# A change to a kernel

A Trainium2 kernel in Tile for eight cores. Each change is traced through the code before it is run; then its result is given, and at the end why.

## The inputs

From the reference program:

~~~python
D_MODEL = 1024
BATCH = 1
SEQ = 512
DEPTH = 1
D_MIX = D_MODEL
D_ATTN = D_MIX // 2
D_LRU = D_MIX - D_ATTN
HEAD_DIM = 64
N_ATTN_HEADS = D_ATTN // HEAD_DIM
N_LRU_BLOCKS = 8
LRU_BLOCK = D_LRU // N_LRU_BLOCKS
CONV_WIDTH = 4
LRU_C = 8.0
Q_BLOCK = 128
N_GROUPS = 4
EXPERTS_PER_GROUP = 4
N_EXPERTS = N_GROUPS * EXPERTS_PER_GROUP
TOP_K_IN_GROUP = 2
D_EXPERT = D_MODEL // 2
LN_EPS = 1e-5
RMS_EPS = 1e-6
NEG_INF = -1e30
DEEPNORM_ALPHA = (2.0 * DEPTH) ** 0.25
DEEPNORM_BETA = (8.0 * DEPTH) ** -0.25
D_IN = 3 * D_ATTN + N_ATTN_HEADS + 2 * D_LRU
kernel_name = "fox_rglru_hmoe_adaln_deepnorm_block"
_first_inputs = setup_float32
_narrow_inputs = setup_float32
~~~

The reference program's inputs, by name, type and shape, before any split over the cores:

~~~text
x: bfloat16 [1, 512, 1024]
c: bfloat16 [1, 1024]
w_ada: bfloat16 [1, 1024, 6144]
b_ada: bfloat16 [1, 6144]
w_in: bfloat16 [1, 1024, 2568]
b_f: bfloat16 [1, 8]
conv_w: bfloat16 [1, 4, 512]
conv_b: bfloat16 [1, 512]
w_rg: bfloat16 [1, 8, 64, 64]
b_rg: bfloat16 [1, 512]
w_ig: bfloat16 [1, 8, 64, 64]
b_ig: bfloat16 [1, 512]
lru_lambda: bfloat16 [1, 512]
g_attn: bfloat16 [1, 512]
g_lru: bfloat16 [1, 512]
w_out: bfloat16 [1, 1024, 1024]
ln1_g: bfloat16 [1, 1024]
ln1_b: bfloat16 [1, 1024]
w_grp: bfloat16 [1, 1024, 4]
b_grp: bfloat16 [1, 4]
w_exp: bfloat16 [1, 1024, 16]
b_exp: bfloat16 [1, 16]
w_e_gate: bfloat16 [1, 16, 1024, 512]
w_e_up: bfloat16 [1, 16, 1024, 512]
w_e_down: bfloat16 [1, 16, 512, 1024]
ln2_g: bfloat16 [1, 1024]
ln2_b: bfloat16 [1, 1024]
~~~

## The kernel

This version passes the check below. Parts that the changes do not touch are left out, as marked.

~~~python
import concourse.bass as bass
import concourse.tile as tile
from concourse import mybir
AF = mybir.ActivationFunctionType
OP = mybir.AluOpType
AX = mybir.AxisListType
F32 = mybir.dt.float32
BF = mybir.dt.bfloat16
ALPHA = 2.0 ** 0.25
EPS_Y = 1e-5 / 2.0 ** 0.5
C8 = ("core_a", "core_b", "hbm")
GROUPS = [list(range(8))]
def input_shard_spec():
    return {
        "c": (None, C8),
        "w_ada": (None, C8, None),
        "b_f": (None, C8),
        "conv_w": (None, None, C8),
        "conv_b": (None, C8),
        "w_rg": (None, C8, None, None),
        "b_rg": (None, C8),
        "w_ig": (None, C8, None, None),
# ... lines 23 to 30 left out
def kernel(tc, ins, outs):
# ... lines 32 to 34 left out
    V, S, G, T = nc.vector, nc.scalar, nc.gpsimd, nc.tensor
    E = mybir.EngineType
    NS = 7
# ... lines 38 to 42 left out
    ):
        cnt = [0]
        def t(shape, dt=F32, name=None, pool=sb, tag=None):
            cnt[0] += 1
            name = name or f"t{cnt[0]}"
            return pool.tile(shape, dt, name=name, tag=tag or name)
        def pf(name):
            return psp.tile([128, 512], F32, name=name, tag="ps")
        def pb(name):
            return psp.tile([128, 1024], BF, name=name, tag="ps")
        L = slice(64, 128)
        modr = t([128, 8, 16], F32, "modr")
        modr2 = t([32, 1024], BF, "modr2")
# ... lines 56 to 58 left out
        xTa = t([128, 8, NS * 128], BF, "xTa")
# ... lines 60 to 66 left out
        wada = t([128, 2048], BF, "wada")
# ... lines 68 to 75 left out
        row1 = t([1, 128], F32, "row1")
        V.memset(row1[:], 1.0)
        epsr = t([1, 2, 2], F32, "epsr")
# ... lines 79 to 84 left out
        S.activation(out=dum2[:], in_=dum[:], func=AF.Silu)
        identf = t([128, 128], F32, "identf")
        G.memset(identf[:], 1.0)
        G.affine_select(out=identf[:], in_=identf[:], pattern=[[-1, 128]], compare_op=OP.is_equal, fill=0.0, base=0, channel_multiplier=1)
        def small(name, shape, sl, src):
            tl = t(shape, BF, name)
            G.dma_start(out=tl[sl], in_=src)
            return tl
        def col64(name, key):
            return small(name, [128, 1], L, ins[key].rearrange("o (p k) -> p (o k)", k=1))
        lam = col64("lam", "lru_lambda")
# ... lines 96 to 102 left out
        ident = t([128, 128], BF, "ident")
        V.tensor_copy(out=ident[:], in_=identf[:])
        bada2 = t([128, 1024], BF, "bada2")
        V.memset(bada2[:], 0.0)
        J = t([128, 2, 64], F32, "J")
        V.tensor_scalar(out=J[:, 0], in0=identf[:, 0:64], scalar1=0.5, scalar2=None, op0=OP.mult)
        V.scalar_tensor_tensor(out=J[:, 0], in0=identf[:, 64:128], scalar=0.5, in1=J[:, 0], op0=OP.mult, op1=OP.add)
        V.tensor_copy(out=J[:, 1], in_=J[:, 0])
        JQ = t([128, 4, 32], F32, "JQ")
        f32_ = t([128, 32], F32, "f32_")
        V.tensor_reduce(out=f32_[:], in_=identf[:].rearrange("p (q c) -> p c q", c=32), axis=AX.X, op=OP.add)
        V.tensor_scalar(out=JQ[:], in0=f32_[:].unsqueeze(1).to_broadcast([128, 4, 32]), scalar1=0.25, scalar2=None, op0=OP.mult)
        f16 = t([128, 16], F32, "f16")
        V.tensor_reduce(out=f16[:], in_=identf[:].rearrange("p (r i) -> p i r", i=16), axis=AX.X, op=OP.add)
        E32 = t([128, 2, 16], BF, "E32")
        V.tensor_copy(out=E32[:], in_=f16[:].unsqueeze(1).to_broadcast([128, 2, 16]))
        ER = t([128, 8, 2, 16], BF, "ER")
# ... lines 120 to 122 left out
        V.tensor_reduce(out=f4[:], in_=identf[0:32, 0:32].rearrange("p (r v) -> p v r", v=4), axis=AX.X, op=OP.add)
        sel = t([32, 2, 128], BF, "sel")
# ... lines 125 to 132 left out
        on128 = t([128, 128], BF, "on128")
        V.memset(on128[:], 1.0)
        with tc.collective(replica_groups=GROUPS,
                           shared_outs=[modr[:], modr2[:], mixr[:], uc[:], cba[:], xTa[:], xres[:], ya[:], og[:]], sems=24) as cc:
            sem = cc.sems
            def exchange(k, dst, src, repeat=None, rearrange=None):
                return cc.remote_dma_broadcast_einops(dst, src, remote_sem=sem[k], repeat=repeat, rearrange=rearrange)
            def arrive(k, n, dst):
                cc.wait_inc(sem[k], n, acquire=[dst])
            scc = t([128, 1], BF, "scc")
# ... lines 143 to 161 left out
            for i in range(4):
                nc.sync.dma_start(out=wb[i][:], in_=ins["w_ada"][0, :, 2048 + i * 1024:3072 + i * 1024])
            nc.sync.dma_start(out=bada2[0:128:32, :], in_=ins["b_ada"][0, 2048:6144].rearrange("(i f) -> i f", i=4))
            wo = t([128, 8, 1024], BF, "wo")
            nc.sync.dma_start(out=wo[0:64], in_=ins["w_out"][0, 0:512].rearrange("(r p) n -> p r n", p=64))
            nc.sync.dma_start(out=wo[64:128], in_=ins["w_out"][0, 512:1024].rearrange("(r p) n -> p r n", p=64))
            xo = t([128, 512], BF, "xo")
            for h in range(2):
                for a in range(4):
                    p0 = h * 64 + a * 16
                    nc.sync.dma_start(out=xo[p0:p0 + 16, :],
                                      in_=ins["x"][0, bass.ds(pid * 16 + a * 128, 16), h * 512:(h + 1) * 512])
            def rowb(name, key, n, nq):
                w = 1024 // nq
                tl = t([nq * n, w], BF, name)
                for h in range(nq):
                    nc.sync.dma_start(out=tl[h * n:(h + 1) * n, :],
                                      in_=ins[key][0:1, h * w:(h + 1) * w].to_broadcast([n, w]))
                return tl
# ... lines 181 to 190 left out
            wd = t([128, 8, 1024], BF, "wd")
            def load_gu(g):
                for u, key in enumerate(("w_e_gate", "w_e_up")):
                    nc.sync.dma_start(out=wgu[:, g, u * 4:u * 4 + 4],
                                      in_=ins[key][0, g * 4:g * 4 + 4].rearrange("e (p r) n -> p e r n", r=8))
            load_gu(0)
            def warm(n):
                pw = pf("pw")
                for _ in range(n):
                    T.matmul(pw[:], lhsT=ident[:], rhs=wada[:, 0:512], start=True, stop=True)
            warm(9)
            xnT = t([128, 8, 512], BF, "xnT")
            st = t([128, 4, 2, 6], F32, "st")
            mv = t([128, 4, 2], F32, "mv")
            rs = t([128, 4], F32, "rs")
            def xstats(i):
                for h in range(2):
                    V.bn_stats(out=st[:, i, h, :], in_=xt[i][:, h * 512:(h + 1) * 512])
                V.bn_aggr(out=mv[:, i, :], in_=st[:, i])
                V.tensor_scalar(out=rs[:, i:i + 1], in0=mv[:, i, 1:2], scalar1=1e-5, scalar2=None, op0=OP.add)
                G.tensor_tensor(out=rs[:, i:i + 1], in0=rs[:, i:i + 1], in1=nhalf[:, 0:1], op=OP.pow)
            def xtr(i):
                xn = t([128, 1024], BF, f"xn{i}", tag=("tr", "ty")[i % 2])
                V.tensor_scalar(out=xn[:], in0=xt[i][:], scalar1=mv[:, i, 0:1], scalar2=rs[:, i:i + 1], op0=OP.subtract, op1=OP.mult)
                pT = pb("pT")
                for k in range(8):
                    T.transpose(pT[:, k * 128:(k + 1) * 128], xn[:, k * 128:(k + 1) * 128], ident[:])
                if i != 3:
                    warm(2)
                (V.tensor_copy if i == 3 else S.copy)(out=xnT[:, :, i * 128:(i + 1) * 128], in_=pT[:].rearrange("p (k n) -> p k n", k=8))
            def xstats_act(i):
                a1 = t([128, 4], F32, "a1")
                jk = t([128, 1024], BF, "jk", tag="gt_f")
                S.activation(out=jk[:], in_=xt[i][:], func=AF.Identity, accum_out=a1[:, 0:1])
                V.tensor_scalar(out=a1[:, 1:2], in0=a1[:, 0:1], scalar1=-1.0 / 1024, scalar2=None, op0=OP.mult)
                V.tensor_scalar(out=mv[:, i, 0:1], in0=a1[:, 0:1], scalar1=1.0 / 1024, scalar2=None, op0=OP.mult)
                S.activation(out=jk[:], in_=xt[i][:], func=AF.Square, bias=a1[:, 1:2], accum_out=a1[:, 2:3])
                return a1
# ... lines 229 to 257 left out
            UO = UOx[:, 1:513]
# ... lines 259 to 280 left out
            for hh in range(2):
# ... lines 282 to 285 left out
                V.scalar_tensor_tensor(out=bada2[:, hh * 512:(hh + 1) * 512], in0=bada2[:, hh * 512:(hh + 1) * 512], scalar=0.125,
                                       in1=psR[:], op0=OP.mult, op1=OP.add)
            n1 = exchange(1, modr2[:], bada2[0:128:32, :], repeat="R i f -> S (R i) f")
            G.memset(wd[:, 0, 0:2], 0.0)
            nc.sync.dma_start(out=wd[:], in_=ins["w_e_down"][0].rearrange("(q e) k n -> (e k) q n", e=2))
            load_gu(1)
            arrive(1, n1, modr2[:])
            psB = pf("psB")
            for k in range(8):
                T.matmul(psB[:, 64:129], lhsT=shb[:, k:k + 1].to_broadcast([128, 128]), rhs=win[:, k, 256:321], start=(k == 0), stop=(k == 7))
# ... lines 296 to 338 left out
            V.tensor_scalar(out=kT[:], in0=p2[0:64, :], scalar1=bq[0:64, 1:2], scalar2=None, op0=OP.add)
            S.activation(out=gl[L], in_=p2[L, :], func=AF.Gelu_apprx_tanh, bias=bq[L, 1:2])
            S.activation(out=ti[L], in_=pi[L, :], func=AF.Tanh, scale=0.5, bias=hb[L, 1:2])
            S.activation(out=aa[L], in_=tr[L], func=AF.Exp, scale=spc[L, 1:2], bias=spc[L, 1:2])
            iot = t([128, NS * 128], mybir.dt.float16, "iot")
            G.iota(iot[:], pattern=[[1, NS * 128]], base=0, channel_multiplier=0, allow_small_or_imprecise_dtypes=True)
            T4 = t([128, 4], F32, "T4")
            G.iota(T4[:], pattern=[[128, 4]], base=0, channel_multiplier=0, allow_small_or_imprecise_dtypes=True)
# ... lines 347 to 355 left out
            V.memset(nb[:], 0.0)
            def rowall(v, name, evict, tag):
                r_ = t([128, 1024], BF, name, tag=tag)
                for h in range(2):
                    p = pf("pm")
                    T.matmul(p[:], lhsT=sel[:, v, :], rhs=modr2[:, h * 512:(h + 1) * 512], start=True, stop=True)
                    if evict is V:
                        V.tensor_scalar(out=r_[:, h * 512:(h + 1) * 512], in0=p[:], scalar1=1.0, scalar2=1.0 / ALPHA, op0=OP.add, op1=OP.mult)
                    else:
                        S.activation(out=r_[:, h * 512:(h + 1) * 512], in_=p[:], func=AF.Copy, scale=1.0 / ALPHA, bias=1.0 / ALPHA)
                return r_
            def rowown(v, name, add, tag):
                p = pf("pm")
                for h in range(2):
                    T.matmul(p[:], lhsT=selh[:, v, h, :], rhs=modr2[:, h * 512:(h + 1) * 512], start=(h == 0), stop=(h == 1))
                r_ = t([128, 512], F32, name, tag=tag)
                S.activation(out=r_[:], in_=p[:], func=AF.Copy, bias=add)
                return r_
            nms, pls = [], []
            def att_qk(i):
                n = (i + 1) * 128
                pl = pf("pl")
                T.matmul(pl[:, 0:n], lhsT=qT[:, i * 128:n], rhs=kT[:, 0:n], start=True, stop=False, skip_group_check=True)
                T.matmul(pl[:, i * 128:n], lhsT=ident[:], rhs=mask[:], start=False, stop=False, skip_group_check=True)
                for j in range(i + 1):
                    for z in range(2):
                        T.matmul(pl[:, j * 128:n], lhsT=spb[:, z, j:j + 1].to_broadcast([128, 128]), rhs=UO[:, 0:n - j * 128],
                                 start=False, stop=(j == i and z == 1), skip_group_check=True)
                pls.append(pl)
            def att_max(i):
                n = (i + 1) * 128
                nm = t([128, 4], F32, f"nm{i}")
                V.tensor_reduce(out=nm[:, 0:1], in_=pls[i][:, 0:n], axis=AX.X, op=OP.max)
                V.tensor_scalar(out=nm[:, 1:2], in0=nm[:, 0:1], scalar1=-1.0, scalar2=None, op0=OP.mult)
                nms.append(nm)
            pes = t([128, 4, 512], BF, "pes", tag="wp")
            def att_exp(i):
                n = (i + 1) * 128
                S.activation(out=pes[:, i, 0:n], in_=pls[i][:, 0:n], func=AF.Exp, bias=nms[i][:, 1:2], accum_out=nms[i][:, 2:3])
            pTs = t([128, 4, 512], BF, "pTs", tag="wada")
            po = []
            mix = t([128, 4, 66], F32, "mix")
            mixb = mix[:].bitcast(BF)
            def att_tr(i):
                n = (i + 1) * 128
                pt = pb("pt")
                for j in range(i + 1):
                    T.transpose(pt[:, j * 128:(j + 1) * 128], pes[:, i, j * 128:(j + 1) * 128], ident[:])
                V.tensor_copy(out=pTs[:, 0:i + 1, i * 128:n], in_=pt[:, 0:n].rearrange("p (j q) -> p j q", q=128))
                V.reciprocal(out=nms[i][:, 3:4], in_=nms[i][:, 2:3])
            def att_pv(i):
                n = (i + 1) * 128
                for j in range(i + 1):
                    T.matmul(po[0][:, i * 64:(i + 1) * 64], lhsT=pTs[:, j, i * 128:n], rhs=vb[:, j, :], start=(j == 0), stop=(j == i))
                junk = t([128, 64], BF, "junk", pool=wk)
                S.activation(out=junk[:], in_=po[0][:, i * 64:(i + 1) * 64], func=AF.Square, scale=nms[i][:, 3:4], accum_out=mix[:, i, 64:65])
                V.scalar_tensor_tensor(out=mixb[:, i, 0:64], in0=po[0][:, i * 64:(i + 1) * 64], scalar=nms[i][:, 3:4], in1=gB[:, 0:64], op0=OP.mult, op1=OP.mult)
            for i in range(4):
                att_qk(i)
            att_max(0)
            att_max(1)
            a2 = t([128, 512], F32, "a2", tag="tr")
            V.tensor_mul(out=a2[L], in0=aa[L], in1=aa[L])
            V.scalar_tensor_tensor(out=a2[L], in0=a2[L], scalar=1.0, in1=ty[L], op0=OP.add, op1=OP.mult)
            att_exp(0)
            att_exp(1)
            att_max(2)
            att_exp(2)
            att_max(3)
            att_exp(3)
            V.scalar_tensor_tensor(out=ti[L], in0=ti[L], scalar=1.0, in1=xcb[L], op0=OP.add, op1=OP.mult)
            sq = t([128, 512], F32, "sq", tag="ty")
            S.activation(out=sq[L], in_=a2[L], func=AF.Sqrt, scale=0.25)
            po.append(pf("po"))
            att_tr(0)
            att_tr(1)
            gt1 = rowall(0, "gt1", V, "x0")
            for r in range(5):
                G.tensor_tensor(out=wo[:, r, :], in0=wo[:, r, :], in1=gt1[:], op=OP.mult)
            V.tensor_mul(out=ti[L], in0=ti[L], in1=sq[L])
            V.tensor_tensor_scan(out=hs[L], data0=aa[L], data1=ti[L], initial=0.0, op0=OP.mult, op1=OP.add)
            att_pv(0)
            att_pv(1)
            att_tr(2)
            lo = t([128, 512], BF, "lo", tag="xcb")
            V.tensor_mul(out=lo[L], in0=hs[L], in1=gl[L])
            plo = pb("plo")
            att_tr(3)
            att_pv(2)
            for a in range(4):
                T.transpose(plo[:, a * 64:(a + 1) * 64], lo[L, a * 128:(a + 1) * 128], ident[L, 64:128])
            plv = plo[:, 0:256].rearrange("p (a n) -> p a n", a=4)
            V.tensor_tensor(out=mixb[:, :, 64:128], in0=plv, in1=gB[:, 64:128].unsqueeze(1).to_broadcast([128, 4, 64]), op=OP.mult)
            for a in range(4):
                junk = t([128, 64], BF, "junk", pool=wk)
                S.activation(out=junk[:], in_=plv[:, a], func=AF.Square, accum_out=mix[:, a, 65:66])
            att_pv(3)
            n2 = exchange(2, mixr[:], mix[:].rearrange("p a n -> p (a n)"), rearrange="R (S i) f -> S (R i) f")
            G.memset(wgu[:, 2, 0, 0, 0:2], 0.0)
            load_gu(2)
            load_gu(3)
            l2g, l2b = rowb("l2g", "ln2_g", 32, 4), rowb("l2b", "ln2_b", 32, 4)
            arrive(2, n2, mixr[:])
            shf = rowown(0, "shf", 0.0, "x1")
            sc1f = rowown(1, "sc1f", 1.0, "x2")
            gtf = rowall(1, "gtf", V, "x3")
            py = pf("py")
            T.matmul(py[:], lhsT=ident[:], rhs=xo[:], start=True, stop=False, skip_group_check=True)
            for r in range(5, 8):
                V.tensor_tensor(out=wo[:, r, :], in0=wo[:, r, :], in1=gt1[:], op=OP.mult)
            G.tensor_copy(out=wr[:, :, 0:4], in_=wrg_[:])
            G.tensor_copy(out=wr[:, :, 4:20], in_=wre_[:])
# ... lines 468 to 471 left out
            D = t([128, 2, 4, 16], F32, "D")
# ... lines 473 to 490 left out
            for r in range(8):
                for h in range(2):
                    T.matmul(py[64 * h:64 * h + 64, :], lhsT=mixs[:, r].rearrange("p a i -> p (a i)"), rhs=wo[:, r, h * 512:(h + 1) * 512],
                             start=False, stop=(r == 7), skip_group_check=True)
            def norm_a(src):
                s6 = t([128, 6], F32, "s6", pool=wk)
                V.bn_stats(out=s6[:], in_=src)
                m2 = t([128, 3], F32, "m2", pool=wk)
                V.bn_aggr(out=m2[:, 0:2], in_=s6[:])
                return m2
            def norm_pairs(src, e_, gain, bias, o, view=None):
                m2 = norm_a(src)
                pj = pf("pj")
# ... lines 504 to 534 left out
            lgt = t([64, 20], F32, "lgt")
            V.tensor_add(out=lgt[:], in0=prt[0:64, 0:20], in1=br[:])
            sm = t([64, 8], F32, "sm")
            V.tensor_reduce(out=sm[:, 0:1], in_=lgt[:, 0:4], axis=AX.X, op=OP.max)
            V.tensor_scalar(out=sm[:, 1:2], in0=sm[:, 0:1], scalar1=-1.0, scalar2=None, op0=OP.mult)
            eg = t([64, 4], F32, "eg")
            S.activation(out=eg[:], in_=lgt[:, 0:4], func=AF.Exp, bias=sm[:, 1:2], accum_out=sm[:, 2:3])
            eq = t([64, 4], F32, "eq")
            V.tensor_scalar(out=eq[:], in0=lgt[:, 0:4], scalar1=sm[:, 0:1], scalar2=None, op0=OP.is_ge)
            run = t([64, 5], F32, "run")
            V.memset(run[:], 0.0)
            V.tensor_tensor_scan(out=run[:, 1:5], data0=eq[:], data1=eq[:], initial=0.0, op0=OP.max, op1=OP.max)
            rt = t([64, 8], BF, "rt")
            oh = t([64, 4], F32, "oh")
            V.tensor_sub(out=oh[:], in0=run[:, 1:5], in1=run[:, 0:4])
            V.tensor_copy(out=rt[:, 4:8], in_=oh[:])
            le = t([64, 4, 4], F32, "le")
            V.tensor_tensor(out=le[:], in0=lgt[:, 4:20].rearrange("p (g e) -> p e g", g=4),
                            in1=oh[:].unsqueeze(1).to_broadcast([64, 4, 4]), op=OP.mult)
            l8 = t([64, 8], F32, "l8")
            V.memset(l8[:], -1e30)
            V.tensor_reduce(out=l8[:, 0:4], in_=le[:], axis=AX.X, op=OP.add)
            top = t([64, 8], F32, "top")
            V.max(out=top[:], in_=l8[:])
            V.tensor_scalar(out=sm[:, 3:4], in0=top[:, 0:1], scalar1=-1.0, scalar2=None, op0=OP.mult)
            ex = t([64, 4], F32, "ex")
            S.activation(out=ex[:], in_=l8[:, 0:4], func=AF.Exp, bias=sm[:, 3:4])
            S.activation(out=sm[:, 4:5], in_=top[:, 1:2], func=AF.Exp, bias=sm[:, 3:4])
            S.activation(out=dum2[:], in_=dum[:], func=AF.Silu)
            V.tensor_scalar(out=sm[:, 4:5], in0=sm[:, 4:5], scalar1=1.0, scalar2=sm[:, 2:3], op0=OP.add, op1=OP.mult)
            V.reciprocal(out=sm[:, 5:6], in_=sm[:, 4:5])
            mk = t([64, 4], F32, "mk")
            V.tensor_scalar(out=mk[:], in0=l8[:, 0:4], scalar1=top[:, 1:2], scalar2=sm[:, 5:6], op0=OP.is_ge, op1=OP.mult)
            V.tensor_mul(out=rt[:, 0:4], in0=ex[:], in1=mk[:])
            n4 = 0
            for a in range(4):
                n4 += exchange(4, cba[:, a, :], rt[a * 16:(a + 1) * 16, :], repeat="R i e -> S (R i) e")
# ... lines 572 to 590 left out
            pos = t([128, 4], F32, "pos")
            V.tensor_reduce(out=pos[:], in_=pq[:], axis=AX.X, op=OP.add)
            P = t([128, 4, NS * 128], BF, "P", tag="xnT")
            for c0, c1 in ((0, 256), (256, NS * 128)):
                for a in range(4):
                    V.tensor_scalar(out=P[:, a, c0:c1], in0=iot[:, c0:c1], scalar1=pos[:, a:a + 1], scalar2=None, op0=OP.is_equal)
            gf = t([128, NS, 4], F32, "gf")
            V.tensor_tensor(out=gf[:], in0=se[:, 1:5].unsqueeze(1).to_broadcast([128, NS, 4]), in1=J7[:], op=OP.is_le)
# ... lines 599 to 601 left out
            V.tensor_scalar(out=gi[:, 0:NS], in0=gs[:], scalar1=3.0, scalar2=None, op0=OP.min)
            V.tensor_copy(out=meta[:, :, 0:4], in_=cba[:, :, 0:4])
            xg = t([128, NS * 128], BF, "xg", tag="x1")
            for k, (c0, c1) in enumerate(((0, 256), (256, 512), (512, NS * 128))):
                pX = pf("pX")
                for a in range(4):
                    T.matmul(pX[:, 0:c1 - c0], lhsT=uc[:, a, 0].rearrange("p h f -> p (h f)"), rhs=P[:, a, c0:c1], start=(a == 0), stop=(a == 3))
                if k == 0:
                    S.copy(out=xg[:, 0:128], in_=pX[:, 0:128])
                    nx0 = exchange(5, xTa[:, :, 0:128], xg[:, 0:128], repeat="R p n -> S p R n")
                    S.copy(out=xg[:, 128:256], in_=pX[:, 128:256])
                    nx1 = exchange(6, xTa[:, :, 128:256], xg[:, 128:256], repeat="R p n -> S p R n")
                else:
                    S.copy(out=xg[:, c0:c1], in_=pX[:, 0:c1 - c0])
                    n = exchange(6 + k, xTa[:, :, c0:c1], xg[:, c0:c1], repeat="R p n -> S p R n")
                    if k == 1:
                        nx2 = n
                    else:
                        nx3 = n
            pm7 = pf("pm7")
            for j in range(NS):
                for a in range(4):
# ... lines 624 to 627 left out
            V.scalar_tensor_tensor(out=ix[:], in0=csl[:, :, 6], scalar=-4096.0, in1=csl[:, :, 4], op0=OP.mult, op1=OP.add)
            idx = t([128, 8], mybir.dt.uint32, "idx")
            V.scalar_tensor_tensor(out=idx[:, 0:NS], in0=ix[:], scalar=4096.0, in1=csl[:, :, 5], op0=OP.add, op1=OP.add)
            arrive(5, nx0, xTa[:, :, 0:128])
            arrive(6, nx1, xTa[:, :, 128:256])
            arrive(7, nx2, xTa[:, :, 256:512])
            arrive(8, nx3, xTa[:, :, 512:NS * 128])
            regs = {}
            hs_, pzs, m2s = {}, {}, {}
            def m_gu(j):
                g = T.value_load(gi[0:1, j:j + 1], min_val=0, max_val=3)
                regs[j] = g
                pg = pf("pg")
                for r in range(8):
                    T.matmul(pg[:], lhsT=xTa[:, r, j * 128:(j + 1) * 128], rhs=wgu[:, bass.ds(g, 1), :, r, :].rearrange("p g u n -> p (g u) n"),
                             start=(r == 0), stop=(r == 7))
                sg = t([128, 256], BF, "sg", pool=wk)
                S.activation(out=sg[:], in_=pg[:, 0:256], func=AF.Silu)
                s2 = t([128, 256], BF, "s2", pool=wk)
                V.tensor_tensor(out=s2[:].rearrange("p (e n) -> p e n", e=4), in0=sg[:].rearrange("p (e n) -> p e n", e=4),
                                in1=csl[:, j, 0:4].unsqueeze(2).to_broadcast([128, 4, 64]), op=OP.mult)
                hh = t([128, 256], BF, "hh", pool=wk)
                V.tensor_mul(out=hh[:], in0=s2[:], in1=pg[:, 256:512])
                hs_[j] = hh
            hTs = {}
            def m_t(j):
                p = pb("pht")
                for q in range(2):
                    T.transpose(p[:, q * 128:(q + 1) * 128], hs_[j][:, q * 128:(q + 1) * 128], ident[:])
                hT = t([128, 2, 128], BF, "hT", pool=wk)
                S.copy(out=hT[:].rearrange("p q n -> p (q n)"), in_=p[:, 0:256])
                hTs[j] = hT
            def m_d(j):
                hT = hTs[j]
                yp = t([128, 1024], BF, f"yp{j}", tag=("win", "wp")[j % 2])
                wdv = wd[:].rearrange("p (g q) n -> p g q n", q=2)
                for h in range(2):
                    pd = pf("pd")
                    for q in range(2):
                        T.matmul(pd[:], lhsT=hT[:, q, :], rhs=wdv[:, bass.ds(regs[j], 1), q, h * 512:(h + 1) * 512].rearrange("p g n -> p (g n)"),
                                 start=(q == 0), stop=(q == 1))
                    S.copy(out=yp[:, h * 512:(h + 1) * 512], in_=pd[:])
                n = exchange(10 + j, ya[:, j, :], yp[:], rearrange="R (S i) f -> S (R i) f")
                arrive(10 + j, n, ya[:, j, :])
            def m_f1(j):
                pz = pf("pz")
                for q in range(4):
                    T.matmul(pz[32 * q:32 * q + 32, 0:256], lhsT=E32[:].rearrange("p a i -> p (a i)"), rhs=ya[:, j, q * 256:(q + 1) * 256],
                             start=True, stop=False, tile_position=(0, 32 * q), skip_group_check=True)
                for r4 in range(4):
                    for q in range(4):
                        h, r = q // 2, (q % 2) * 4 + r4
                        T.matmul(pz[32 * q:32 * q + 32, r4 * 64:(r4 + 1) * 64], lhsT=ER[:, r].rearrange("p a i -> p (a i)"),
                                 rhs=xres[:, j * 128 + h * 64:j * 128 + (h + 1) * 64],
                                 start=False, stop=(r4 == 3), tile_position=(0, 32 * q), skip_group_check=True)
                pzs[j] = pz
                m2 = norm_a(pz[:, 0:256])
                V.scalar_tensor_tensor(out=m2[:, 1:2], in0=m2[:, 0:1], scalar=m2[:, 0:1], in1=m2[:, 1:2], op0=OP.mult, op1=OP.add)
                m2s[j] = m2
            def m_f2(j):
                src, m2 = pzs[j][:, 0:256], m2s[j]
                pj = pf("pj")
                T.matmul(pj[:, 0:2], lhsT=row1[:], rhs=epsr[:, 0, :], start=True, stop=False, skip_group_check=True)
                T.matmul(pj[:, 0:2], lhsT=JQ[:].rearrange("p a b -> p (a b)"), rhs=m2[:, 0:2], start=False, stop=True, skip_group_check=True)
                q = t([128, 4], F32, "q4", pool=wk)
                V.tensor_copy(out=q[:, 0:1], in_=pj[:, 0:1])
                V.tensor_mul(out=q[:, 1:2], in0=q[:, 0:1], in1=q[:, 0:1])
                V.tensor_sub(out=q[:, 1:2], in0=pj[:, 1:2], in1=q[:, 1:2])
                G.tensor_tensor(out=q[:, 2:3], in0=q[:, 1:2], in1=nhalf[:, 0:1], op=OP.pow)
                tm = t([128, 256], F32, "tmz", pool=wk)
                V.scalar_tensor_tensor(out=tm[:], in0=src, scalar=q[:, 0:1], in1=l2g[:], op0=OP.subtract, op1=OP.mult)
                zb = t([128, 256], BF, "zb", pool=wk)
                V.scalar_tensor_tensor(out=zb[:], in0=tm[:], scalar=q[:, 2:3], in1=l2b[:], op0=OP.mult, op1=OP.add)
                n = 0
                for z in range(4):
                    n += exchange(17 + j, og[:, j, z * 256:(z + 1) * 256], zb[32 * z:32 * z + 16, :], repeat="R i f -> S (R i) f")
                arrive(17 + j, n, og[:, j, :])
            def m_out(j):
                G.indirect_dma_start(out=out[0], out_offset=bass.IndirectOffsetOnAxis(ap=idx[:, j:j + 1], axis=0),
                                     in_=og[:, j, :], in_offset=None, bounds_check=511, oob_is_err=False)
            m_gu(0)
            m_gu(1)
            m_t(0)
            xs = t([128, NS * 128], BF, "xs", tag="x2")
            for j0, j1 in ((0, 4), (4, NS)):
                pR = pf("pR")
# ... lines 714 to 717 left out
                V.tensor_copy(out=xs[:, j0 * 128:j1 * 128], in_=pR[:, 0:(j1 - j0) * 128])
            nr = exchange(9, xres[:], xs[:], rearrange="R (S i) f -> S (R i) f")
            arrive(9, nr, xres[:])
            m_d(0)
            for j in range(2, NS):
                m_gu(j)
                if j >= 4:
                    m_f2(j - 4)
                m_t(j - 1)
                if j >= 3:
                    m_f1(j - 3)
                m_d(j - 1)
                if j >= 5:
                    m_out(j - 5)
            m_t(NS - 1)
            m_f1(NS - 3)
            m_d(NS - 1)
            m_f2(NS - 4)
            m_out(NS - 5)
            m_f2(NS - 3)
            m_f1(NS - 2)
            m_f2(NS - 2)
            m_out(NS - 4)
            m_f1(NS - 1)
            m_f2(NS - 1)
            for j in range(NS - 3, NS):
                m_out(j)
~~~

## The check

Each version is built for the chip and then run in the instruction-level simulator with its race detector on. The run must end, and the outputs must be finite and agree with the reference within bounds. A version can fail by a data race, a semaphore race, a deadlock, NaN or inf, wrong values, a read of memory that it has not written, or a refusal by the build. The simulator fills memory that was never written with NaN and refuses most reads of bytes that still belong to an earlier tile. Tile gives a tile its slot at its first write; tiles of one tag take their slots in the order in which the code first writes them, while other ready work may be reordered; a deadlock over slots is found when the kernel is built.

## Change 1, to the kernel above

~~~diff
--- before.py
+++ after.py
@@ -162,9 +162,6 @@
             for i in range(4):
                 nc.sync.dma_start(out=wb[i][:], in_=ins["w_ada"][0, :, 2048 + i * 1024:3072 + i * 1024])
             nc.sync.dma_start(out=bada2[0:128:32, :], in_=ins["b_ada"][0, 2048:6144].rearrange("(i f) -> i f", i=4))
-            wo = t([128, 8, 1024], BF, "wo")
-            nc.sync.dma_start(out=wo[0:64], in_=ins["w_out"][0, 0:512].rearrange("(r p) n -> p r n", p=64))
-            nc.sync.dma_start(out=wo[64:128], in_=ins["w_out"][0, 512:1024].rearrange("(r p) n -> p r n", p=64))
             xo = t([128, 512], BF, "xo")
             for h in range(2):
                 for a in range(4):
@@ -193,7 +190,6 @@
                 for u, key in enumerate(("w_e_gate", "w_e_up")):
                     nc.sync.dma_start(out=wgu[:, g, u * 4:u * 4 + 4],
                                       in_=ins[key][0, g * 4:g * 4 + 4].rearrange("e (p r) n -> p e r n", r=8))
-            load_gu(0)
             def warm(n):
                 pw = pf("pw")
                 for _ in range(n):
@@ -286,9 +282,12 @@
                 V.scalar_tensor_tensor(out=bada2[:, hh * 512:(hh + 1) * 512], in0=bada2[:, hh * 512:(hh + 1) * 512], scalar=0.125,
                                        in1=psR[:], op0=OP.mult, op1=OP.add)
             n1 = exchange(1, modr2[:], bada2[0:128:32, :], repeat="R i f -> S (R i) f")
-            G.memset(wd[:, 0, 0:2], 0.0)
+            wo = t([128, 8, 1024], BF, "wo")
+            G.memset(wo[:, 0, 0:2], 0.0)
+            nc.sync.dma_start(out=wo[0:64], in_=ins["w_out"][0, 0:512].rearrange("(r p) n -> p r n", p=64))
+            nc.sync.dma_start(out=wo[64:128], in_=ins["w_out"][0, 512:1024].rearrange("(r p) n -> p r n", p=64))
+            load_gu(0)
             nc.sync.dma_start(out=wd[:], in_=ins["w_e_down"][0].rearrange("(q e) k n -> (e k) q n", e=2))
-            load_gu(1)
             arrive(1, n1, modr2[:])
             psB = pf("psB")
             for k in range(8):
@@ -339,6 +338,13 @@
             V.tensor_scalar(out=kT[:], in0=p2[0:64, :], scalar1=bq[0:64, 1:2], scalar2=None, op0=OP.add)
             S.activation(out=gl[L], in_=p2[L, :], func=AF.Gelu_apprx_tanh, bias=bq[L, 1:2])
             S.activation(out=ti[L], in_=pi[L, :], func=AF.Tanh, scale=0.5, bias=hb[L, 1:2])
+            pc = pf("pc")
+            for i in range(4):
+                for z in range(2):
+                    T.matmul(pc[:, i * 128:512], lhsT=spb[:, z, i:i + 1].to_broadcast([128, 128]), rhs=UO[:, 0:512 - i * 128],
+                             start=(i + z == 0), stop=(i == 3 and z == 1), skip_group_check=True)
+            cum = t([128, 512], F32, "cum")
+            V.tensor_copy(out=cum[:], in_=pc[:])
             S.activation(out=aa[L], in_=tr[L], func=AF.Exp, scale=spc[L, 1:2], bias=spc[L, 1:2])
             iot = t([128, NS * 128], mybir.dt.float16, "iot")
             G.iota(iot[:], pattern=[[1, NS * 128]], base=0, channel_multiplier=0, allow_small_or_imprecise_dtypes=True)
@@ -371,29 +377,32 @@
                 r_ = t([128, 512], F32, name, tag=tag)
                 S.activation(out=r_[:], in_=p[:], func=AF.Copy, bias=add)
                 return r_
-            nms, pls = [], []
+            gt1 = t([128, 1024], BF, "gt1")
+            pgt1 = []
+            for h in range(2):
+                p = pf("pm")
+                T.matmul(p[:], lhsT=sel[:, 0, :], rhs=modr2[:, h * 512:(h + 1) * 512], start=True, stop=True)
+                pgt1.append(p)
+            nms, pls, lgs = [], [], []
             def att_qk(i):
                 n = (i + 1) * 128
                 pl = pf("pl")
                 T.matmul(pl[:, 0:n], lhsT=qT[:, i * 128:n], rhs=kT[:, 0:n], start=True, stop=False, skip_group_check=True)
-                T.matmul(pl[:, i * 128:n], lhsT=ident[:], rhs=mask[:], start=False, stop=False, skip_group_check=True)
-                for j in range(i + 1):
-                    for z in range(2):
-                        T.matmul(pl[:, j * 128:n], lhsT=spb[:, z, j:j + 1].to_broadcast([128, 128]), rhs=UO[:, 0:n - j * 128],
-                                 start=False, stop=(j == i and z == 1), skip_group_check=True)
+                T.matmul(pl[:, i * 128:n], lhsT=ident[:], rhs=mask[:], start=False, stop=True, skip_group_check=True)
                 pls.append(pl)
             def att_max(i):
                 n = (i + 1) * 128
                 nm = t([128, 4], F32, f"nm{i}")
-                V.tensor_reduce(out=nm[:, 0:1], in_=pls[i][:, 0:n], axis=AX.X, op=OP.max)
-                V.tensor_scalar(out=nm[:, 1:2], in0=nm[:, 0:1], scalar1=-1.0, scalar2=None, op0=OP.mult)
+                lg = t([128, 512], F32, f"lg{i}", tag=f"x{i}")
+                V.tensor_tensor_reduce(out=lg[:, 0:n], in0=pls[i][:, 0:n], in1=cum[:, 0:n], scale=-1.0, scalar=1e38,
+                                       op0=OP.add, op1=OP.min, accum_out=nm[:, 1:2])
+                lgs.append(lg)
                 nms.append(nm)
             pes = t([128, 4, 512], BF, "pes", tag="wp")
             def att_exp(i):
                 n = (i + 1) * 128
-                S.activation(out=pes[:, i, 0:n], in_=pls[i][:, 0:n], func=AF.Exp, bias=nms[i][:, 1:2], accum_out=nms[i][:, 2:3])
+                S.activation(out=pes[:, i, 0:n], in_=lgs[i][:, 0:n], func=AF.Exp, scale=-1.0, bias=nms[i][:, 1:2], accum_out=nms[i][:, 2:3])
             pTs = t([128, 4, 512], BF, "pTs", tag="wada")
-            po = []
             mix = t([128, 4, 66], F32, "mix")
             mixb = mix[:].bitcast(BF)
             def att_tr(i):
@@ -406,61 +415,65 @@
             def att_pv(i):
                 n = (i + 1) * 128
                 for j in range(i + 1):
-                    T.matmul(po[0][:, i * 64:(i + 1) * 64], lhsT=pTs[:, j, i * 128:n], rhs=vb[:, j, :], start=(j == 0), stop=(j == i))
+                    T.matmul(po[:, i * 64:(i + 1) * 64], lhsT=pTs[:, j, i * 128:n], rhs=vb[:, j, :], start=(j == 0), stop=(j == i))
+                V.scalar_tensor_tensor(out=mixb[:, i, 0:64], in0=po[:, i * 64:(i + 1) * 64], scalar=nms[i][:, 3:4], in1=gB[:, 0:64], op0=OP.mult, op1=OP.mult)
                 junk = t([128, 64], BF, "junk", pool=wk)
-                S.activation(out=junk[:], in_=po[0][:, i * 64:(i + 1) * 64], func=AF.Square, scale=nms[i][:, 3:4], accum_out=mix[:, i, 64:65])
-                V.scalar_tensor_tensor(out=mixb[:, i, 0:64], in0=po[0][:, i * 64:(i + 1) * 64], scalar=nms[i][:, 3:4], in1=gB[:, 0:64], op0=OP.mult, op1=OP.mult)
+                S.activation(out=junk[:], in_=po[:, i * 64:(i + 1) * 64], func=AF.Square, scale=nms[i][:, 3:4], accum_out=mix[:, i, 64:65])
             for i in range(4):
                 att_qk(i)
             att_max(0)
             att_max(1)
+            for h in range(2):
+                V.tensor_scalar(out=gt1[:, h * 512:(h + 1) * 512], in0=pgt1[h][:], scalar1=1.0, scalar2=1.0 / ALPHA, op0=OP.add, op1=OP.mult)
+            for r in range(5):
+                G.tensor_tensor(out=wo[:, r, :], in0=wo[:, r, :], in1=gt1[:], op=OP.mult)
             a2 = t([128, 512], F32, "a2", tag="tr")
+            att_max(2)
             V.tensor_mul(out=a2[L], in0=aa[L], in1=aa[L])
             V.scalar_tensor_tensor(out=a2[L], in0=a2[L], scalar=1.0, in1=ty[L], op0=OP.add, op1=OP.mult)
-            att_exp(0)
-            att_exp(1)
-            att_max(2)
-            att_exp(2)
             att_max(3)
-            att_exp(3)
-            V.scalar_tensor_tensor(out=ti[L], in0=ti[L], scalar=1.0, in1=xcb[L], op0=OP.add, op1=OP.mult)
+            for i in range(4):
+                att_exp(i)
             sq = t([128, 512], F32, "sq", tag="ty")
             S.activation(out=sq[L], in_=a2[L], func=AF.Sqrt, scale=0.25)
-            po.append(pf("po"))
+            V.scalar_tensor_tensor(out=ti[L], in0=ti[L], scalar=1.0, in1=xcb[L], op0=OP.add, op1=OP.mult)
+            po = pf("po")
             att_tr(0)
             att_tr(1)
-            gt1 = rowall(0, "gt1", V, "x0")
-            for r in range(5):
-                G.tensor_tensor(out=wo[:, r, :], in0=wo[:, r, :], in1=gt1[:], op=OP.mult)
+            att_pv(0)
+            att_tr(2)
             V.tensor_mul(out=ti[L], in0=ti[L], in1=sq[L])
             V.tensor_tensor_scan(out=hs[L], data0=aa[L], data1=ti[L], initial=0.0, op0=OP.mult, op1=OP.add)
-            att_pv(0)
+            att_tr(3)
             att_pv(1)
-            att_tr(2)
+            att_pv(2)
             lo = t([128, 512], BF, "lo", tag="xcb")
             V.tensor_mul(out=lo[L], in0=hs[L], in1=gl[L])
+            lo2 = t([128, 512], BF, "lo2", tag="kT")
+            S.activation(out=lo2[L], in_=lo[L], func=AF.Square)
+            att_pv(3)
             plo = pb("plo")
-            att_tr(3)
-            att_pv(2)
             for a in range(4):
                 T.transpose(plo[:, a * 64:(a + 1) * 64], lo[L, a * 128:(a + 1) * 128], ident[L, 64:128])
             plv = plo[:, 0:256].rearrange("p (a n) -> p a n", a=4)
             V.tensor_tensor(out=mixb[:, :, 64:128], in0=plv, in1=gB[:, 64:128].unsqueeze(1).to_broadcast([128, 4, 64]), op=OP.mult)
+            pss = pf("pss")
             for a in range(4):
-                junk = t([128, 64], BF, "junk", pool=wk)
-                S.activation(out=junk[:], in_=plv[:, a], func=AF.Square, accum_out=mix[:, a, 65:66])
-            att_pv(3)
+                T.matmul(pss[:, a:a + 1], lhsT=lo2[L, a * 128:(a + 1) * 128], rhs=on128[L, 0:1], start=True, stop=True)
+            V.tensor_copy(out=mix[:, :, 65:66], in_=pss[:, 0:4].unsqueeze(2))
             n2 = exchange(2, mixr[:], mix[:].rearrange("p a n -> p (a n)"), rearrange="R (S i) f -> S (R i) f")
-            G.memset(wgu[:, 2, 0, 0, 0:2], 0.0)
+            G.memset(wgu[:, 1, 0, 0, 0:2], 0.0)
+            load_gu(1)
             load_gu(2)
             load_gu(3)
             l2g, l2b = rowb("l2g", "ln2_g", 32, 4), rowb("l2b", "ln2_b", 32, 4)
             arrive(2, n2, mixr[:])
             shf = rowown(0, "shf", 0.0, "x1")
             sc1f = rowown(1, "sc1f", 1.0, "x2")
-            gtf = rowall(1, "gtf", V, "x3")
+            gtf = rowall(1, "gtf", S, "x3")
             py = pf("py")
             T.matmul(py[:], lhsT=ident[:], rhs=xo[:], start=True, stop=False, skip_group_check=True)
+            warm(4)
             for r in range(5, 8):
                 V.tensor_tensor(out=wo[:, r, :], in0=wo[:, r, :], in1=gt1[:], op=OP.mult)
             G.tensor_copy(out=wr[:, :, 0:4], in_=wrg_[:])
@@ -535,37 +548,36 @@
             lgt = t([64, 20], F32, "lgt")
             V.tensor_add(out=lgt[:], in0=prt[0:64, 0:20], in1=br[:])
             sm = t([64, 8], F32, "sm")
+            run = t([64, 5], F32, "run")
+            V.memset(run[:], 0.0)
+            l8 = t([64, 16], F32, "l8")
+            V.memset(l8[:], -1e30)
             V.tensor_reduce(out=sm[:, 0:1], in_=lgt[:, 0:4], axis=AX.X, op=OP.max)
-            V.tensor_scalar(out=sm[:, 1:2], in0=sm[:, 0:1], scalar1=-1.0, scalar2=None, op0=OP.mult)
-            eg = t([64, 4], F32, "eg")
-            S.activation(out=eg[:], in_=lgt[:, 0:4], func=AF.Exp, bias=sm[:, 1:2], accum_out=sm[:, 2:3])
             eq = t([64, 4], F32, "eq")
             V.tensor_scalar(out=eq[:], in0=lgt[:, 0:4], scalar1=sm[:, 0:1], scalar2=None, op0=OP.is_ge)
-            run = t([64, 5], F32, "run")
-            V.memset(run[:], 0.0)
             V.tensor_tensor_scan(out=run[:, 1:5], data0=eq[:], data1=eq[:], initial=0.0, op0=OP.max, op1=OP.max)
             rt = t([64, 8], BF, "rt")
             oh = t([64, 4], F32, "oh")
             V.tensor_sub(out=oh[:], in0=run[:, 1:5], in1=run[:, 0:4])
-            V.tensor_copy(out=rt[:, 4:8], in_=oh[:])
+            V.tensor_scalar(out=sm[:, 1:2], in0=sm[:, 0:1], scalar1=-1.0, scalar2=None, op0=OP.mult)
+            eg = t([64, 4], F32, "eg")
+            S.activation(out=eg[:], in_=lgt[:, 0:4], func=AF.Exp, bias=sm[:, 1:2], accum_out=sm[:, 2:3])
             le = t([64, 4, 4], F32, "le")
             V.tensor_tensor(out=le[:], in0=lgt[:, 4:20].rearrange("p (g e) -> p e g", g=4),
                             in1=oh[:].unsqueeze(1).to_broadcast([64, 4, 4]), op=OP.mult)
-            l8 = t([64, 8], F32, "l8")
-            V.memset(l8[:], -1e30)
+            V.tensor_copy(out=rt[:, 4:8], in_=oh[:])
             V.tensor_reduce(out=l8[:, 0:4], in_=le[:], axis=AX.X, op=OP.add)
-            top = t([64, 8], F32, "top")
-            V.max(out=top[:], in_=l8[:])
-            V.tensor_scalar(out=sm[:, 3:4], in0=top[:, 0:1], scalar1=-1.0, scalar2=None, op0=OP.mult)
-            ex = t([64, 4], F32, "ex")
-            S.activation(out=ex[:], in_=l8[:, 0:4], func=AF.Exp, bias=sm[:, 3:4])
-            S.activation(out=sm[:, 4:5], in_=top[:, 1:2], func=AF.Exp, bias=sm[:, 3:4])
+            V.max(out=l8[:, 8:16], in_=l8[:, 0:8])
+            dl = t([64, 16], F32, "dl")
+            V.tensor_scalar(out=dl[:, 0:10], in0=l8[:, 0:10], scalar1=l8[:, 8:9], scalar2=None, op0=OP.subtract)
+            ex = t([64, 16], F32, "ex")
+            S.activation(out=ex[:, 0:10], in_=dl[:, 0:10], func=AF.Exp)
             S.activation(out=dum2[:], in_=dum[:], func=AF.Silu)
-            V.tensor_scalar(out=sm[:, 4:5], in0=sm[:, 4:5], scalar1=1.0, scalar2=sm[:, 2:3], op0=OP.add, op1=OP.mult)
+            V.tensor_scalar(out=sm[:, 4:5], in0=ex[:, 9:10], scalar1=1.0, scalar2=sm[:, 2:3], op0=OP.add, op1=OP.mult)
             V.reciprocal(out=sm[:, 5:6], in_=sm[:, 4:5])
             mk = t([64, 4], F32, "mk")
-            V.tensor_scalar(out=mk[:], in0=l8[:, 0:4], scalar1=top[:, 1:2], scalar2=sm[:, 5:6], op0=OP.is_ge, op1=OP.mult)
-            V.tensor_mul(out=rt[:, 0:4], in0=ex[:], in1=mk[:])
+            V.tensor_scalar(out=mk[:], in0=l8[:, 0:4], scalar1=l8[:, 9:10], scalar2=sm[:, 5:6], op0=OP.is_ge, op1=OP.mult)
+            V.tensor_mul(out=rt[:, 0:4], in0=ex[:, 0:4], in1=mk[:])
             n4 = 0
             for a in range(4):
                 n4 += exchange(4, cba[:, a, :], rt[a * 16:(a + 1) * 16, :], repeat="R i e -> S (R i) e")
@@ -591,7 +603,7 @@
             pos = t([128, 4], F32, "pos")
             V.tensor_reduce(out=pos[:], in_=pq[:], axis=AX.X, op=OP.add)
             P = t([128, 4, NS * 128], BF, "P", tag="xnT")
-            for c0, c1 in ((0, 256), (256, NS * 128)):
+            for c0, c1 in ((0, 128), (128, 512), (512, NS * 128)):
                 for a in range(4):
                     V.tensor_scalar(out=P[:, a, c0:c1], in0=iot[:, c0:c1], scalar1=pos[:, a:a + 1], scalar2=None, op0=OP.is_equal)
             gf = t([128, NS, 4], F32, "gf")
@@ -602,22 +614,13 @@
             V.tensor_scalar(out=gi[:, 0:NS], in0=gs[:], scalar1=3.0, scalar2=None, op0=OP.min)
             V.tensor_copy(out=meta[:, :, 0:4], in_=cba[:, :, 0:4])
             xg = t([128, NS * 128], BF, "xg", tag="x1")
-            for k, (c0, c1) in enumerate(((0, 256), (256, 512), (512, NS * 128))):
+            nx = []
+            for k, (c0, c1) in enumerate(((0, 128), (128, 256), (256, 512), (512, NS * 128))):
                 pX = pf("pX")
                 for a in range(4):
                     T.matmul(pX[:, 0:c1 - c0], lhsT=uc[:, a, 0].rearrange("p h f -> p (h f)"), rhs=P[:, a, c0:c1], start=(a == 0), stop=(a == 3))
-                if k == 0:
-                    S.copy(out=xg[:, 0:128], in_=pX[:, 0:128])
-                    nx0 = exchange(5, xTa[:, :, 0:128], xg[:, 0:128], repeat="R p n -> S p R n")
-                    S.copy(out=xg[:, 128:256], in_=pX[:, 128:256])
-                    nx1 = exchange(6, xTa[:, :, 128:256], xg[:, 128:256], repeat="R p n -> S p R n")
-                else:
-                    S.copy(out=xg[:, c0:c1], in_=pX[:, 0:c1 - c0])
-                    n = exchange(6 + k, xTa[:, :, c0:c1], xg[:, c0:c1], repeat="R p n -> S p R n")
-                    if k == 1:
-                        nx2 = n
-                    else:
-                        nx3 = n
+                S.copy(out=xg[:, c0:c1], in_=pX[:, 0:c1 - c0])
+                nx.append(exchange(5 + k, xTa[:, :, c0:c1], xg[:, c0:c1], repeat="R p n -> S p R n"))
             pm7 = pf("pm7")
             for j in range(NS):
                 for a in range(4):
@@ -628,12 +631,13 @@
             V.scalar_tensor_tensor(out=ix[:], in0=csl[:, :, 6], scalar=-4096.0, in1=csl[:, :, 4], op0=OP.mult, op1=OP.add)
             idx = t([128, 8], mybir.dt.uint32, "idx")
             V.scalar_tensor_tensor(out=idx[:, 0:NS], in0=ix[:], scalar=4096.0, in1=csl[:, :, 5], op0=OP.add, op1=OP.add)
-            arrive(5, nx0, xTa[:, :, 0:128])
-            arrive(6, nx1, xTa[:, :, 128:256])
-            arrive(7, nx2, xTa[:, :, 256:512])
-            arrive(8, nx3, xTa[:, :, 512:NS * 128])
+            arrive(5, nx[0], xTa[:, :, 0:128])
+            arrive(6, nx[1], xTa[:, :, 128:256])
+            arrive(7, nx[2], xTa[:, :, 256:512])
+            arrive(8, nx[3], xTa[:, :, 512:NS * 128])
             regs = {}
             hs_, pzs, m2s = {}, {}, {}
+            pgs = {}
             def m_gu(j):
                 g = T.value_load(gi[0:1, j:j + 1], min_val=0, max_val=3)
                 regs[j] = g
@@ -643,6 +647,9 @@
                              start=(r == 0), stop=(r == 7))
                 sg = t([128, 256], BF, "sg", pool=wk)
                 S.activation(out=sg[:], in_=pg[:, 0:256], func=AF.Silu)
+                pgs[j] = pg, sg
+            def m_h(j):
+                pg, sg = pgs[j]
                 s2 = t([128, 256], BF, "s2", pool=wk)
                 V.tensor_tensor(out=s2[:].rearrange("p (e n) -> p e n", e=4), in0=sg[:].rearrange("p (e n) -> p e n", e=4),
                                 in1=csl[:, j, 0:4].unsqueeze(2).to_broadcast([128, 4, 64]), op=OP.mult)
@@ -666,7 +673,7 @@
                     for q in range(2):
                         T.matmul(pd[:], lhsT=hT[:, q, :], rhs=wdv[:, bass.ds(regs[j], 1), q, h * 512:(h + 1) * 512].rearrange("p g n -> p (g n)"),
                                  start=(q == 0), stop=(q == 1))
-                    S.copy(out=yp[:, h * 512:(h + 1) * 512], in_=pd[:])
+                    (V.tensor_copy if j == NS - 1 and h == 0 else S.copy)(out=yp[:, h * 512:(h + 1) * 512], in_=pd[:])
                 n = exchange(10 + j, ya[:, j, :], yp[:], rearrange="R (S i) f -> S (R i) f")
                 arrive(10 + j, n, ya[:, j, :])
             def m_f1(j):
@@ -684,16 +691,19 @@
                 m2 = norm_a(pz[:, 0:256])
                 V.scalar_tensor_tensor(out=m2[:, 1:2], in0=m2[:, 0:1], scalar=m2[:, 0:1], in1=m2[:, 1:2], op0=OP.mult, op1=OP.add)
                 m2s[j] = m2
-            def m_f2(j):
-                src, m2 = pzs[j][:, 0:256], m2s[j]
+            qs = {}
+            def m_f2a(j):
+                m2 = m2s[j]
                 pj = pf("pj")
-                T.matmul(pj[:, 0:2], lhsT=row1[:], rhs=epsr[:, 0, :], start=True, stop=False, skip_group_check=True)
-                T.matmul(pj[:, 0:2], lhsT=JQ[:].rearrange("p a b -> p (a b)"), rhs=m2[:, 0:2], start=False, stop=True, skip_group_check=True)
+                T.matmul(pj[:, 0:2], lhsT=JQ[:].rearrange("p a b -> p (a b)"), rhs=m2[:, 0:2], start=True, stop=True)
                 q = t([128, 4], F32, "q4", pool=wk)
-                V.tensor_copy(out=q[:, 0:1], in_=pj[:, 0:1])
-                V.tensor_mul(out=q[:, 1:2], in0=q[:, 0:1], in1=q[:, 0:1])
-                V.tensor_sub(out=q[:, 1:2], in0=pj[:, 1:2], in1=q[:, 1:2])
+                V.tensor_copy(out=q[:, 0:2], in_=pj[:, 0:2])
+                V.tensor_mul(out=q[:, 3:4], in0=q[:, 0:1], in1=q[:, 0:1])
+                V.scalar_tensor_tensor(out=q[:, 1:2], in0=q[:, 1:2], scalar=EPS_Y, in1=q[:, 3:4], op0=OP.add, op1=OP.subtract)
                 G.tensor_tensor(out=q[:, 2:3], in0=q[:, 1:2], in1=nhalf[:, 0:1], op=OP.pow)
+                qs[j] = q
+            def m_f2b(j):
+                src, q = pzs[j][:, 0:256], qs[j]
                 tm = t([128, 256], F32, "tmz", pool=wk)
                 V.scalar_tensor_tensor(out=tm[:], in0=src, scalar=q[:, 0:1], in1=l2g[:], op0=OP.subtract, op1=OP.mult)
                 zb = t([128, 256], BF, "zb", pool=wk)
@@ -706,8 +716,7 @@
                 G.indirect_dma_start(out=out[0], out_offset=bass.IndirectOffsetOnAxis(ap=idx[:, j:j + 1], axis=0),
                                      in_=og[:, j, :], in_offset=None, bounds_check=511, oob_is_err=False)
             m_gu(0)
-            m_gu(1)
-            m_t(0)
+            m_h(0)
             xs = t([128, NS * 128], BF, "xs", tag="x2")
             for j0, j1 in ((0, 4), (4, NS)):
                 pR = pf("pR")
@@ -718,27 +727,29 @@
                 V.tensor_copy(out=xs[:, j0 * 128:j1 * 128], in_=pR[:, 0:(j1 - j0) * 128])
             nr = exchange(9, xres[:], xs[:], rearrange="R (S i) f -> S (R i) f")
             arrive(9, nr, xres[:])
-            m_d(0)
-            for j in range(2, NS):
+            for j in range(1, NS):
+                m_t(j - 1)
                 m_gu(j)
+                if j >= 3:
+                    m_f2a(j - 3)
+                m_h(j)
+                if j >= 3:
+                    m_f2b(j - 3)
+                m_d(j - 1)
+                if j >= 2:
+                    m_f1(j - 2)
                 if j >= 4:
-                    m_f2(j - 4)
-                m_t(j - 1)
-                if j >= 3:
-                    m_f1(j - 3)
-                m_d(j - 1)
-                if j >= 5:
-                    m_out(j - 5)
+                    m_out(j - 4)
             m_t(NS - 1)
-            m_f1(NS - 3)
+            m_f2a(NS - 3)
             m_d(NS - 1)
-            m_f2(NS - 4)
-            m_out(NS - 5)
-            m_f2(NS - 3)
+            m_f2b(NS - 3)
             m_f1(NS - 2)
-            m_f2(NS - 2)
+            m_f2a(NS - 2)
+            m_f2b(NS - 2)
             m_out(NS - 4)
             m_f1(NS - 1)
-            m_f2(NS - 1)
+            m_f2a(NS - 1)
+            m_f2b(NS - 1)
             for j in range(NS - 3, NS):
                 m_out(j)
~~~

### Trace

1. Hunks in order.
 - `wo` tile and its loads, and `load_gu(0)`, move to after `exchange(1, ...)`. A Pool memset on `wo[:, 0, 0:2]` is added, the one on `wd` goes, and `load_gu(1)` goes from here.
 - New PSUM tile `pc` (tag "ps") and new SBUF tile `cum`, 2 KiB per partition.
 - `gt1` gets its own tag (2 KiB) and its two "pm" banks are filled before `att_qk`.
 - `att_qk` loses the `spb` matmuls. `att_max` uses `tensor_tensor_reduce` into `lg{i}` (tags x0..x3). `att_exp` reads `lg`.
 - `po` becomes a plain name. Attention calls are reordered. `lo2` (tag "kT") and `pss` (tag "ps") replace four Square activations.
 - After exchange 2: memset on `wgu[:, 1, ...]` and `load_gu(1)`. `gtf` is evicted by ScalarE. `warm(4)` is added after the first `py` matmul.
 - Router: `l8` grows to [64,16], `dl` is new, `ex` grows to [64,16], `top` goes.
 - `P` is built in three pieces, `pX` in four, with a list `nx` on semaphores 5..8.
 - Expert stage: `m_gu` is split into `m_gu`/`m_h`, `m_f2` into `m_f2a`/`m_f2b`, one eviction moves to VectorE, and the loop is re-staged.

2. Weight loads. `wo[0:64]` and `wo[64:128]` still cover all of `wo`, and the multiplies by `gt1` come later in the code. `wd[:]` is written whole: `(e k)` = 2*64 = 128 rows, q = 8. `load_gu` for g = 0, 1, 2, 3 is still called once each, before `m_gu`. The memset on `wgu[:, 1, 0, 0, 0:2]` precedes `load_gu(1)`, which overwrites those bytes. Closed.

3. Does `cum` equal the removed terms? For block i the old code added, for j = 0..i, a term to columns j*128..n from `UO[:, 0:n - j*128]`. `pc` adds each j to columns j*128..512. For i = 1, n = 256: j = 2 and 3 touch only columns from 256 on, so `cum[:, 0:256]` holds j = 0 and 1 only. The first matmul, i + z = 0, has `start` true and covers all 512 columns; the other seven accumulate. The assignment of `spb` lies in omitted lines, so its place before `pc` cannot be seen; no fault is taken from that.

4. `att_max` computes `lg` = -(pl + cum), with a minimum starting from 1e38, so `nm[:, 1:2]` is minus the row maximum. `att_exp` with scale -1 and that bias gives exp(logit - max). A masked entry near -1e30 becomes 1e30, below 1e38. One PSUM input and one SBUF input keep within the Trainium skill's PSUM page, which allows VectorE at most one tensor input from PSUM. `nm[:, 0:1]` is no longer read. `lg` is 512 fp32 = 2048 bytes; `lg1`, `lg2`, `lg3` are last read by `att_exp`, before `shf`, `sc1f`, `gtf` take x1, x2, x3. Closed.

5. `lo2` on "kT": `kT` is last read by `att_qk(3)`, before `lo2` is written. `pss` has K = 64 on partitions 64..127 for both operands. Its four `start` matmuls write columns 0..3; a later `start` clears bits, not data. `mix[:, :, 65:66]` is thus filled for all four a. Closed.

6. PSUM slots as the code lists them: `pm`, `pm`, `pl0`..`pl3`, then `pt0`, `pt1`, `po`, `pt2`, `pt3`, `plo`, `pss`, the later "pm" tiles, `py`, `pw`. `po` takes its slot at its first write, the matmul in `att_pv(0)`, not at `po = pf("po")`. The `pl` tiles have their last reader (`att_max(3)`) before any `pt`, and `pgt1` before that. So few banks are held there; by count alone no shortage shows.

7. What does the added `warm(4)` read? Its body is `T.matmul(pw[:], lhsT=ident[:], rhs=wada[:, 0:512], start=True, stop=True)`. `wada` is `t([128, 2048], BF, "wada")`, so its tag is "wada". The attention code has `pTs = t([128, 4, 512], BF, "pTs", tag="wada")`, also 4096 bytes per partition. Both come from the default pool `sb`. In the code, `pTs` is first written in `att_tr(0)`, well before `warm(4)`. The earlier visible calls `warm(9)` and `warm(2)` are before that write. So this call is a new, late reader of the earlier tile of the tag.

8. What happens to the slot? A tile's release depends on all its accessors. `wada` now has four accessors after the `py` matmul. If the tag has one slot, the first write of `pTs`, `V.tensor_copy(out=pTs[:, 0:1, 0:128], ...)` in `att_tr(0)`, waits for those four matmuls. The pool line that sets the slot count is left out. But `sb` serves every large buffer under its own tag, `wgu` alone at 4*8*8*64*2 = 32 KiB per partition, and reuse is arranged by explicit shared tags; that fits one slot.

9. Can the scheduler escape by running `warm(4)` early? The matmuls need `ident`, `wada` and a slot for `pw`, and neither operand depends on attention. But `pw` has tag "ps", and tiles of one tag are first written in code order. Before this `pw` come `po`, `pt2`, `pt3`, `plo`, `pss`, the "pm" tiles and `py`. The first write of `po` is `att_pv(0)`, `lhsT=pTs[:, 0, 0:128]`, which needs `pTs` written. The cycle is therefore:
 - the copy into `pTs` waits for the release of `wada`;
 - the release waits for the `warm(4)` matmuls;
 - `warm(4)` waits for its `pw` slot, behind `po`;
 - `po` waits for a matmul reading `pTs`.
No reordering breaks it, because the order of first writes within "ps" is fixed.

10. Could the late read instead reach `pTs` data quietly, or be refused as a stale read? That needs `pTs` to take the slot before the last `wada` access, which a release that counts all accessors forbids. Could the name `wada` be rebound in an omitted line to another tile? Nothing printed does so, and the visible loads keep later weights in `wb`.

11. Remaining places. Router: `V.max` puts the sorted eight into `l8[:, 8:16]`; columns 8 and 9 are the two largest. `dl[:, 0:10]` is written whole, and `ex[:, 9:10]` is exp(second - first), as `sm[:, 4:5]` was. Columns 4..7 give exp of about -1e30, which is 0. Pieces (0,128), (128,512), (512,896) of `P` cover the four `pX` pieces. Semaphores 5..8 match the four arrivals.

12. Expert loop. At j = 3: `m_t(2)`, `m_gu(3)`, `m_f2a(0)`, `m_h(3)`, `m_f2b(0)`, `m_d(2)`, `m_f1(1)`. `m_f1(0)` ran at j = 2, after `m_d(0)` at j = 1. At j = 6 `m_f1(4)`, `m_f2b(3)` and `m_out(2)` run. The tail runs f2 for 4, 5, 6 and out for 3, 4, 5, 6. In `m_f2a`, `EPS_Y` is added on VectorE in place of the `epsr` matmul, whose values are in omitted lines; no contradiction shows.

13. Weighing. One fault stands: the late `wada` read in `warm(4)` closes a slot cycle with `pTs` and `po`. It holds on every schedule if "wada" has one slot, and it is met when the kernel is built, before any value is computed. The forecast is a deadlock over slots.

Verdict before the run: it deadlocks (chance of passing: 5 in 100).

### Result

The version deadlocked.

~~~text
concourse.bass_interp.DeadlockException: Deadlock detected!
Tile pTs_577 (needed by I-623, InstTensorCopy from kernel.py::413) is waiting for a slot of tag 'wada' of pool 'sb' (bufs=1); all of that tag's slots are held by wada_125.
If the tiles on a line above must be live at the same time, raise bufs= for their tag or give some of them another tag.
Core 0, ins I-624, InstReciprocal from kernel.py::414 deadlocked waiting for instruction I-623, InstTensorCopy from kernel.py::413 to start in instruction I-624
Core 0, ins I-628, InstTensorCopy from kernel.py::413 deadlocked waiting for instruction I-624, InstReciprocal from kernel.py::414 to start in instruction I-628
Core 0, ins I-629, InstReciprocal from kernel.py::414 deadlocked waiting for instruction I-628, InstTensorCopy from kernel.py::413 to start in instruction I-629
Core 0, ins I-630, InstMatmult from kernel.py::418 deadlocked waiting for instruction I-623, InstTensorCopy from kernel.py::413 to complete in instruction I-630
Core 0, ins I-631, InstTensorScalarPtr from kernel.py::419 deadlocked waiting for instruction I-624, InstReciprocal from kernel.py::414 to complete in instruction I-631
Core 0, ins I-631, InstTensorScalarPtr from kernel.py::419 deadlocked waiting for instruction I-630, InstMatmult from kernel.py::418 to complete in instruction I-631
Core 0, ins I-631, InstTensorScalarPtr from kernel.py::419 deadlocked waiting for instruction I-629, InstReciprocal from kernel.py::414 to start in instruction I-631
Core 0, ins I-633, InstActivation from kernel.py::421 deadlocked waiting for instruction I-624, InstReciprocal from kernel.py::414 to complete in instruction I-633
Core 0, ins I-633, InstActivation from kernel.py::421 deadlocked waiting for instruction I-631, InstTensorScalarPtr from kernel.py::419 to complete in instruction I-633
Core 0, ins I-635, InstMatmult from kernel.py::412 deadlocked waiting fo
~~~

## Trying a fix

Steps 7 to 9 found it: `wada_125` holds the only slot (bufs=1) that `pTs_577` needs at I-623, because `warm(4)` reads `wada`. A repair must give that call another written operand. `xo` is one, and the preceding `py` matmul reads it.

~~~diff
--- before.py
+++ after.py
@@ -191,8 +191,8 @@
                     nc.sync.dma_start(out=wgu[:, g, u * 4:u * 4 + 4],
                                       in_=ins[key][0, g * 4:g * 4 + 4].rearrange("e (p r) n -> p e r n", r=8))
-            def warm(n):
+            def warm(n, src=wada):
                 pw = pf("pw")
                 for _ in range(n):
-                    T.matmul(pw[:], lhsT=ident[:], rhs=wada[:, 0:512], start=True, stop=True)
+                    T.matmul(pw[:], lhsT=ident[:], rhs=src[:, 0:512], start=True, stop=True)
             warm(9)
             xnT = t([128, 8, 512], BF, "xnT")
@@ -474,5 +474,5 @@
             py = pf("py")
             T.matmul(py[:], lhsT=ident[:], rhs=xo[:], start=True, stop=False, skip_group_check=True)
-            warm(4)
+            warm(4, xo)
             for r in range(5, 8):
                 V.tensor_tensor(out=wo[:, r, :], in0=wo[:, r, :], in1=gt1[:], op=OP.mult)
~~~

The late matmuls now read `xo`, whose eight loads fill all 128 rows and 512 columns, so `wada` is released after its early readers and `pTs` can be written. No tile or byte is added; `pw` still takes one "ps" slot. The remaining risk is a second fault hidden by the deadlock, in the reordered attention or the re-staged expert loop, where slot counts and some producers lie in left-out lines. The printed order there shows no cycle, so a pass is likely. Chance of passing: 85 in 100.

The patched version passed the check.

The patched version passed, so the deadlock is gone and no second fault showed in the check; it was not run on a chip. The patch cures the fault for the check. It gives up nothing of the change: `warm(4, xo)` keeps its four matmuls, and the `py` matmul before them already reads `xo`. The earlier printed calls still read `wada`, rightly, so no other printed place needs mending. The try says that a repair must give the call another operand; that is too strong. Giving `pTs` a tag of its own or raising the slot count of the tag, the two ways that the message names, would also break the cycle if SBUF has the room; neither was run.

## Why change 1 failed

The deciding rule is that of Tile's slots: a tile's first write waits for the release of the tile that holds its slot, and a release depends on every accessor, also one that the code lists later. Before the change, every printed `warm` call stood above the first write of `pTs`, so `wada` could be released in time. The printed message shows the matmul of `att_pv(0)`, I-630, which first writes `po`, waiting for the copy into `pTs`, I-623. That `warm(4)` in turn waits behind `po` is not in the printed part of the message; it comes from the order of first writes within "ps".

On a chip. The build stops while the instructions are being ordered, so no program exists and nothing reaches a chip.

The trace in hindsight. The forecast was right. Steps 7 to 9 decided it and hold.

Step 8 rested on a left-out pool line for "if the tag has one slot"; the message settles it. Step 3 left the place of the `spb` assignment open, and step 12 the values of `epsr`; the patched version keeps both pieces of code unchanged and passes, so neither makes the check fail. The trace named no second fault, and the run of the patched version showed none.

To carry over. When a call is added to a helper that reads a fixed tile, check whether a later tile that needs the same slot is first written above the new call, and whether anything that the call needs, an operand or the slot of its own output, waits for that later tile. If both hold, no order of the instructions can release the slot.
